# A change to a kernel

A Trainium2 kernel in raw Bass. Each change is traced through the code before it is run; then its result is given, and at the end why.

## The inputs

From the reference program:

~~~python
D_MODEL = 1024
BATCH = 1
SEQ = 1024
DEPTH = 1
DEC_BATCH = 8
DEC_SEQ = 8
PAST_LEN = 1024
PAGE_SIZE = 128
M_HEADS = 4
M_DQK = 128
M_DV = D_MODEL // M_HEADS
M_CHUNK = 64
A_HEADS = 16
A_KV = 4
A_HD = D_MODEL // A_HEADS
A_GROUP = A_HEADS // A_KV
WINDOW = 128
WIN_CACHE = min(WINDOW, PAST_LEN)
D_FF = 4 * D_MODEL
EPS = 1e-6
F_BIAS = 3.0
_SIZES = (M_HEADS * M_DQK, M_HEADS * M_DQK, M_HEADS * M_DV, M_HEADS * M_DV, M_HEADS, M_HEADS,
          A_HEADS * A_HD, A_KV * A_HD, A_KV * A_HD, D_MODEL, D_MODEL)
D_IN = 2 * M_HEADS * M_DQK + 2 * M_HEADS * M_DV + 2 * M_HEADS + A_HEADS * A_HD + 2 * A_KV * A_HD + 2 * D_MODEL
kernel_name = 'hybrid_mlstm_swa_sink_decoder_step'
_drawn_inputs = setup_inputs
def setup_inputs(seed: int = 0) -> dict:
    key = jax.random.key(seed)
    ks = jax.random.split(key, 20)
    nrm = lambda k, shape, scale: jax.random.normal(k, shape, jnp.float32) * scale
    b_i = nrm(ks[9], (DEPTH, M_HEADS), 0.1)
    b_f = F_BIAS + nrm(ks[10], (DEPTH, M_HEADS), 0.5)
    return {
        'x_prompt': nrm(ks[0], (BATCH, SEQ, D_MODEL), 1.0),
        'x_sample': nrm(ks[1], (DEC_BATCH, DEC_SEQ, D_MODEL), 1.0),
        'state_C': nrm(ks[2], (DEPTH, DEC_BATCH, M_HEADS, M_DQK, M_DV), 0.3),
        'state_n': nrm(ks[3], (DEPTH, DEC_BATCH, M_HEADS, M_DQK), 1.0),
        'state_m': jax.random.uniform(ks[4], (DEPTH, DEC_BATCH, M_HEADS), jnp.float32, -1.0, 1.0),
        'cache_k': nrm(ks[5], (DEPTH, DEC_BATCH, WIN_CACHE, A_KV, A_HD), 1.0),
        'cache_v': nrm(ks[6], (DEPTH, DEC_BATCH, WIN_CACHE, A_KV, A_HD), 1.0),
        'norm_attn': 1.0 + nrm(ks[7], (DEPTH, D_MODEL), 0.02),
        'w_in': nrm(ks[8], (DEPTH, D_MODEL, D_IN), D_MODEL ** -0.5),
        'b_gate': jnp.concatenate([b_i, b_f], axis=-1),
        'mlstm_norm': 1.0 + nrm(ks[11], (DEPTH, M_HEADS * M_DV), 0.02),
        'sinks': nrm(ks[12], (DEPTH, A_HEADS), 0.5),
        'w_out': nrm(ks[13], (DEPTH, D_MODEL, D_MODEL), D_MODEL ** -0.5),
        'norm_mlp': 1.0 + nrm(ks[14], (DEPTH, D_MODEL), 0.02),
        'w_up': nrm(ks[15], (DEPTH, D_MODEL, D_FF), D_MODEL ** -0.5),
        'w_down': nrm(ks[16], (DEPTH, D_FF, D_MODEL), D_FF ** -0.5),
        'norm_final': 1.0 + nrm(ks[17], (D_MODEL,), 0.02),
    }
def setup_inputs(seed=0):
    import zlib
    import numpy as np
    out = dict(_drawn_inputs(seed))
    spreads = {}
    factors = {'mlstm_norm': 21.572, 'sinks': 200.0, 'norm_mlp': 9.047, 'norm_final': 23.528}
    for name, (base, spread) in spreads.items():
        noise = np.random.default_rng([zlib.crc32(name.encode()), seed]).standard_normal(out[name].shape)
        drawn = base * np.exp(spread * noise) if base else spread * noise
        out[name] = __import__('jax').numpy.asarray(drawn.astype(out[name].dtype))
    for name, factor in factors.items():
        out[name] = (out[name] * factor).astype(out[name].dtype)
    return out
~~~

## The kernel

This version passes the check below. Parts that the changes do not touch are left out, as marked.

~~~python
from contextlib import ExitStack
import concourse.bass as bass
from concourse import mybir
F32 = mybir.dt.float32
F32R = mybir.dt.float32r
I32 = mybir.dt.int32
ALU = mybir.AluOpType
ACT = mybir.ActivationFunctionType
P = 128
D = 1024
SEQ = 1024
NSEQ = 8
DSEQ = 8
T = SEQ + NSEQ * DSEQ
NT = (T + P - 1) // P
# ... lines 16 to 46 left out
    out = [("v", 0), ("v", 1), ("mk", 0), ("mq", 0), ("v", 2), ("v", 3), ("mk", 1), ("mq", 1)]
    out += [("av",), ("mo", 0, 0), ("ga", 0, 0), ("mo", 0, 1)]
    out += [("ak",)] + [("aq", p, gg) for p in range(2) for gg in range(2)]
    out += [("ga", 0, 1)] + [(kind, 1, gg) for gg in range(2) for kind in ("mo", "ga")]
    out += [("gb", p, gg) for p in range(2) for gg in range(2)]
    out += [("out", cq) for cq in range(4)]
    return out
BLOCKS = block_list()
NPROJ = len(BLOCKS) - 4
NATURAL = ("v", "av", "out")
def n_units(b):
    return NT if BLOCKS[b][0] in NATURAL else 2 * len(CHUNKS)
FIRST_UNIT = [sum(n_units(x) for x in range(b)) for b in range(NPROJ + 1)]
PROJ_UNITS = FIRST_UNIT[NPROJ]
OUT_UNITS = 4 * NT
B_MLP = len(BLOCKS)
RING = 3
SPLIT_AT = 3
WARM = 14
NB = SEQ // P
MASKW = WIN + (2 * NSEQ - 1) * DSEQ
UP_UNITS = 2 * len(CHUNKS)
LAST_UNITS = 2 * NT
DN_ORDER = [NT - 1, 0, 4, 1, 5, 2, 6, 3, 7]
NS = NSEQ * DSEQ
FIRST_ORDER = [(0, 0), (0, 1), (0, 2), (1, 1), (1, 2), (1, 0)]
UP_ORDER = [(0, 1), (0, 2), (1, 1), (1, 2), (0, 0), (1, 0)]
HT = SEQ // 2
HB = HT // P
HD2 = D // 2
LAST = NG - 1
A11, A12, A22, A21, S1, S2, S3, S4 = 0, 1, 2, 3, 3, 4, 5, 6
B11, B12, B21, B22, T1, T2, T3, T4 = range(8)
PLACE = ["P5 0", "P5 1", "P5 2", "P5 3", "P1 0", "N 0", "P1 1", "N 1", "P1 2", "P7 0", "P7 1", "P1 3", "P7 2", "P7 3",
         "P2 0", "P6 0", "P6 1", "P2 1", "P6 2", "P6 3", "P2 2", "P4 0", "P4 1", "P2 3", "P4 2", "P4 3",
         "P3 0", "P3 1", "P3 2", "P3 3"]
BY_POOL = [x for x in PLACE if x[:2] in ("P1", "P2")]
BY_DVE = [x for x in PLACE if x[:2] not in ("P1", "P2")]
DN_UNITS, DN_READS, DN_COPIES = len(PLACE), len(BY_DVE), len(BY_POOL)
BANKS = 8
LAST_BANKS = (4, 5, 6, 7, 2, 3)
def up_unit_of(g, u):
    return (FIRST_ORDER if isinstance(g, int) and g == 0 else UP_ORDER)[u]
def unit_bank(g, u):
    return (0, 1, 2, 3, 6, 7)[u] if isinstance(g, int) and g == 0 else (6, 7, 0, 1, 2, 3)[u]
def hid_parts(g, u):
    tile, c = up_unit_of(g, u)
    c0, cn = CHUNKS[c]
    out = []
    if tile:
        if c0 < SEQ:
            out.append((A12 * HT + c0, c0, min(cn, SEQ - c0)))
    else:
        if c0 < HT:
            out.append((A11 * HT + c0, c0, min(cn, HT - c0)))
        if isinstance(g, int) and g == LAST and c0 + cn > HT:
            lo = max(c0, HT)
            out.append((A21 * HT + lo - HT, lo, min(c0 + cn, SEQ) - lo))
    return tile, out, max(c0 + cn - SEQ, 0)
def tile_of(t):
    return t % NT if t < 2 * NT else DN_ORDER[t % NT]
def units_of(first, last):
    return [(b, u) for b in range(first, last + 1) for u in range(n_units(b))]
def spread(units, slots):
    n, out, at = sum(slots), [], 0
    for k in range(len(slots)):
        upto = -(-len(units) * sum(slots[:k + 1]) // n)
        out.append(units[at:upto])
        at = upto
    return out
# ... lines 117 to 125 stand in the diff
    for x in SLOTS:
        out.append(parts[at:at + len(x)])
        at += len(x)
    return parts[0], out
FILL_ML = [ml_fills(units_of(4, 7), 2), ml_fills(units_of(8, 11), 1)]
def tile_of_step(s):
    return ORDER[s % NT]
def chunks_before(s):
    p, x = divmod(s, NT)
    return p * (NT - 1) + x - (x > SAMPLE_AT)
def samples_before(s):
    p, x = divmod(s, NT)
    return p + (x > SAMPLE_AT)
def pairs_in(x):
    return {SAMPLE_AT: (0, 1)}.get(x, (x - SAMPLE_AT + 1,) if x > SAMPLE_AT else ())
PAIRS = NSEQ
def pairs_before(s):
    p, x = divmod(s, NT)
    return p * PAIRS + sum(len(pairs_in(y)) for y in range(x))
HALF = 2 * NB
FILL_ATT = spread(units_of(15, 23), W_P0 + W_SS + W_P1)
FILL_P0, FILL_SS, FILL_P1 = FILL_ATT[:HALF + 1], FILL_ATT[HALF + 1:-HALF - 1], FILL_ATT[-HALF - 1:]
ATT_FIRST = FIRST_UNIT[15]
ATT_UNITS = [sum(len(x) for x in y) for y in (FILL_P0, FILL_SS, FILL_P1)]
BANK_OF, BANK_BEFORE, _used = [], [], {}
for _n in range(PROJ_UNITS):
    _at = _n - ATT_FIRST
    in_prompt = 0 <= _at < ATT_UNITS[0] or ATT_UNITS[0] + ATT_UNITS[1] <= _at < sum(ATT_UNITS)
    BANK_OF.append(_n % 2 if in_prompt else _n % RING)
    BANK_BEFORE.append(_used.get(BANK_OF[_n]))
    _used[BANK_OF[_n]] = _n
GATES = {}
for _b in range(NPROJ):
    if BLOCKS[_b][0] in ("mo", "ga", "gb"):
        for _u in range(n_units(_b)):
            GATES[_b, _u] = len(GATES)
def layer_kernel(nc, x_prompt, x_sample, state_C, state_n, state_m, cache_k, cache_v, norm_attn, w_in, b_gate,
                 mlstm_norm, sinks, w_out, norm_mlp, w_up, w_down, norm_final,
                 y_prompt, y_sample, p_C, p_n, p_m, p_k, p_v, s_C, s_n, s_m, s_k, s_v):
    xs_flat = x_sample.rearrange("b t d -> (b t) d")
    ys_flat = y_sample.rearrange("b t d -> (b t) d")
    def x_rows(i):
        return x_prompt[0, i * P:(i + 1) * P, :] if i < NT - 1 else xs_flat
    def y_rows(i):
        return y_prompt[0, i * P:(i + 1) * P, :] if i < NT - 1 else ys_flat
    w_in_k = w_in[0].rearrange("(k p) c -> p k c", p=P)
    w_up_k = w_up[0].rearrange("(k p) c -> p k c", p=P)
    w_dn_k = w_down[0].rearrange("(k p) c -> p k c", p=P)
    gate_rows = nc.dram_tensor("gate_rows", (2, MH, T), F32, kind="Internal").ap()
    ends_dram = nc.dram_tensor("ends_dram", (MH, 16), F32, kind="Internal").ap()
    mask_dram = nc.dram_tensor("mask_dram", (DSEQ, MASKW), F32, kind="Internal").ap()
    ctx = ExitStack()
    with ctx:
        def scope_alloc(stack):
            def alloc(name, shape, dt=F32):
                return stack.enter_context(nc.sbuf_tensor(name, shape, dt))
            return alloc
        sb = scope_alloc(ctx)
        def sem(name):
            return ctx.enter_context(nc.semaphore(name))
        bank = [ctx.enter_context(nc.psum_tensor(f"bank{n}", [P, 512], F32)) for n in range(8)]
        ident = sb("ident", [P, P])
        with ExitStack() as s:
            kout = scope_alloc(s)("kout", [P, 2, NKV * HD])
        gain_b = sb("gain_b", [P, D])
        with ExitStack() as s:
            raw = scope_alloc(s)("raw", [P, 2, BLK])
        w_lo = sb("w_lo", [P, 2, BLK], F32R)
        w_hi = sb("w_hi", [P, 2, BLK], F32R)
        xT_hi = sb("xT_hi", [P, KT, T], F32R)
# ... lines 196 to 331 left out
        ml_we = sem("ml_we")
        ml_sw = sem("ml_sw")
        ml_qs = sem("ml_qs")
        ml_kw = sem("ml_kw")
# ... lines 336 to 348 left out
        ml_su = sem("ml_su")
        ml_sc = sem("ml_sc")
# ... lines 351 to 456 left out
        def _(sp):
            def load_block(b):
# ... lines 459 to 480 left out
                else:
                    c0 = {"aq": C_AQ, "mo": C_MO, "ga": C_GA, "gb": C_GB}[kind]
                    _, p, gg = BLOCKS[b]
# ... lines 484 to 527 left out
            def load_bc(s):
                p, i = s // S_PER, tile_of_step(s)
# ... lines 530 to 545 left out
            def store_pair(p, g):
                hh, j = divmod(g, PAIRS // 2)
                h = 2 * p + hh
                sp.wait_ge(ml_sc, PAIRS * p + g + 1)
# ... lines 550 to 553 left out
            def mlstm(p):
                s0 = p * S_PER
                first, slots = FILL_ML[p]
# ... lines 557 to 563 left out
                for x in range(S_PER):
                    if s0 + x + 2 < 2 * S_PER:
                        load_bc(s0 + x + 2)
                    for units in slots[x]:
# ... lines 568 to 583 left out
            def fill(units):
                for b, u in units:
                    if u == 0:
                        load_block(b + 1)
# ... lines 588 to 681 left out
        def _(pe):
# ... lines 683 to 705 left out
                for step in range(3 * KT):
                    (w, x), k = PASSES[step // KT], step % KT
                    if n == 0 and step == KT // 2:
                        pe.wait_ge(w_hi_done, 1)
                    if n == 0 and step == 2 * KT:
                        norm_transposes(1, xn)
                    if u == 0 and step == 2 * KT:
                        pe.wait_ge(w_lo_done, b + 1)
                    if BLOCKS[b][0] in NATURAL:
                        rhs = w_view(w, b, k)
                        out = bank[BANK_OF[n]][0:rows_of(u), 0:WCOLS + 8 if b == 0 else WCOLS]
                        lhsT = x[:, k, cols(u)]
                    else:
                        tile, (c0, cn) = u // 3, CHUNKS[u % 3]
                        lhsT = w_stat(w, b, k, tile)
                        rhs = x[:, k, c0:c0 + cn]
                        out = bank[BANK_OF[n]][:, 0:cn]
                    last = nc.tensor.matmul(out, lhsT, rhs, start=(step == 0), stop=(step == 3 * KT - 1))
                last.then_inc(gemm_a, 1)
            def gate_transposes():
                pe.wait_ge(free_a, NT)
                def part(b, at, tiles, c):
                    for x, i in enumerate(tiles):
                        last = tr(bank[b][0:MH, at + x * P:at + x * P + rows_of(i)],
                                  gnat[0:rows_of(i), i, c:c + MH], rows_of(i))
                    return last
                pe.wait_ge(norm_lo, 2 * NT)
                part(4, 0, range(0, 4), 0).then_inc(gate_tp, 1)
                part(5, 0, range(4, 8), 0).then_inc(gate_tp, 1)
                part(6, 0, [8], 0)
                part(6, 64, [8], MH).then_inc(gate_tp, 1)
                part(7, 0, range(0, 4), MH).then_inc(gate_tp, 1)
                pe.wait_ge(gate_ev, 1)
                part(4, 0, range(4, 8), MH).then_inc(gate_tp, 1)
            def q4_transposes():
                pe.wait_ge(gate_exp, 3)
                pe.wait_ge(gate_ev, 6)
                for b, tiles in ((4, range(0, 4)), (5, range(4, 8)), (6, [8])):
                    for x, i in enumerate(tiles):
                        last = tr(bank[b][0:rows_of(i), x * P:x * P + P], q4[:, cols(i)], P)
                    last.then_inc(gate_q4, 1)
            def ml_scores(s):
                p, i = s // S_PER, tile_of_step(s)
                n = rows_of(i)
                if chunks_before(s):
                    pe.wait_ge(ml_c, chunks_before(s))
                if pairs_before(s):
                    pe.wait_ge(ml_sc, pairs_before(s))
                for hh in range(2):
                    last = tr(bank[4][0:n, hh * P:(hh + 1) * P], mk(p, hh, cols(i)), P)
                last.then_inc(ml_kt, 1)
                for hh in range(2):
                    last = nc.tensor.matmul(bank[5][0:n, hh * P:hh * P + n], mk(p, hh, cols(i)), mq(p, hh, cols(i)),
                                            start=True, stop=True)
                last.then_inc(ml_st, 1)
            def ml_step(s):
                p, i = s // S_PER, tile_of_step(s)
                n = rows_of(i)
                pe.wait_ge(ml_sw, s + 1)
                pe.wait_ge(ml_qs, s + 1)
                if s >= 1:
                    pe.wait_ge(ml_h0, s)
                    pe.wait_ge(ml_h1, s)
                c = (NT - 1) * p + i
                if c:
                    pe.wait_ge(ml_c, c)
                for hh in range(2):
                    last = nc.tensor.matmul(bank[6 + hh][0:n, 0:VA], wgt[0:n, s % 2, hh, 0:n],
                                            vaug[p][0:n, i, hh, :], start=True, stop=(i == 0))
                    if i > 0:
                        last = nc.tensor.matmul(bank[6 + hh][0:n, 0:VA], qs[:, s % 2, hh, 0:n], Cst[:, p, hh, :],
# ... lines 777 to 782 stand in the diff
                last.then_inc(ml_u, 1)
            def ml_sampled(s):
                p, i = s // S_PER, NT - 1
                n = rows_of(i)
                pe.wait_ge(ml_sw, s + 1)
                pe.wait_ge(ml_qs, s + 1)
                pe.wait_ge(ml_h0, s)
                pe.wait_ge(ml_h1, s)
                for hh in range(2):
                    nc.tensor.matmul(bank[6 + hh][0:n, 0:VA], wgt[0:n, s % 2, hh, 0:n], vaug[p][0:n, i, hh, :],
                                     start=True, stop=False)
                for hh in range(2):
                    pe.wait_ge(cin_in[hh], 32 * (p + 1))
                    for j in range(4):
                        for half in range(2):
                            last = nc.tensor.matmul(bank[6 + hh][32 * half:32 * half + 32, 0:VA],
                                                    qz[:, hh, half, 32 * j:32 * j + 32], Cin[:, hh, 4 * half + j, :],
                                                    start=False, stop=(j == 3))
                last.then_inc(ml_n, 1)
# ... lines 802 to 810 stand in the diff
                    pe.wait_ge(ml_sc, PAIRS * p + g)
                for half in range(2):
                    rows = slice(32 * half, 32 * half + 32)
                    last = nc.tensor.matmul(bank[4 + half][:, 0:VA], kwz[rows, hh, j, :], vaug[p][rows, i, hh, :],
                                            start=True, stop=True)
                last.then_inc(ml_su, 1)
            def ml_transposes(s):
                n = rows_of(tile_of_step(s))
                pe.wait_ge(ml_hn, s + 1)
                if s >= 1:
                    pe.wait_ge(ml_te, s)
                for g in range(GRP):
                    last = tr(bank[3][:, g * P:g * P + n],
                              hh_b[0:n, s % 2, g, :, :].rearrange("t h c -> t (h c)"), n)
                last.then_inc(ml_t, 1)
            def mlstm(p):
                pe.wait_ge(free_a, FIRST_UNIT[4 * p + 4])
                pe.wait_ge(gate_nat, 1)
                if p:
                    pe.wait_ge(ones, 1)
                s0 = p * S_PER
                first, slots = FILL_ML[p]
                ml_scores(s0)
                fill(first)
# ... lines 835 to 851 stand in the diff
                        ml_scores(s + 1)
                        fill(slots[x][-1])
                ml_transposes(s0 + NT - 1)
            def at_scores(u):
                i, p, gg = at_unit(u)
                if u >= 2:
                    pe.wait_ge(at_e, u - 1)
                for g in range(2):
                    for qb in range(2):
                        k0, k1 = (64 * qb if i else P), 192 + 64 * qb
                        for half in range(2):
                            at, q = slice(64 * half, 64 * half + 64), slice(64 * qb, 64 * qb + 64)
                            last = nc.tensor.matmul(score_bank(u, half)[q, g * 256 + k0:g * 256 + k1],
                                                    aqT[at, p * GRP + 2 * gg + g, i * P + 64 * qb:i * P + 64 * qb + 64],
                                                    akT[at, p, (i - 1) * P + k0:(i - 1) * P + k1], start=True, stop=True)
                last.then_inc(at_s, 1)
            def at_transposes(u):
                pe.wait_ge(at_p, u + 1)
                if u >= 1:
                    pe.wait_ge(at_pc, u)
                for x in range(GRP):
                    last = tr(bank[6][:, x * P:(x + 1) * P], prob[:, u % 2, x, :], P)
                last.then_inc(at_t, 1)
            def at_values(pair):
                i, p, _ = at_unit(2 * pair)
                if pair == NB:
                    pe.wait_ge(ss_o, NSEQ)
                elif pair:
                    pe.wait_ge(at_o, pair)
                u = 2 * pair + 1
                for kb in range(2):
                    if kb:
                        pe.wait_ge(at_p1, u + 1)
                    elif i:
                        pe.wait_ge(at_p0, prev_count(u))
                    if kb or i:
                        for half in range(2):
                            kv = 2 * p + half
                            out = bank[7][64 * half:64 * half + 64, :].rearrange("d (a c) -> d a c", a=2)
                            last = nc.tensor.matmul(out, avn[:, i - 1 + kb, kv * HD:(kv + 1) * HD],
                                                    pT[:, :, kb, 256 * half:256 * half + 256],
                                                    start=(kb == 0 or i == 0), stop=(kb == 1))
                last.then_inc(at_v, 1)
            def ss_keys(b):
                pe.wait_ge(kc_in[b % 2], 16 * (b // 2 + 1))
                if b >= 1:
                    pe.wait_ge(sk_e, b)
                for p in range(2):
                    last = tr(bank[3][:, p * P:(p + 1) * P], kc[:, b % 2, p * P:(p + 1) * P], P)
                last.then_inc(sk_t, 1)
            def ss_scores(b):
                pe.wait_ge(sk_e, b + 1)
                pe.wait_ge(ss_q, 1)
                if b >= 1:
                    pe.wait_ge(ss_m, b)
                for kv in range(NKV):
                    p, half = divmod(kv, 2)
                    at = slice(64 * half, 64 * half + 64)
                    q = qsmp[at, p, b, :, :].rearrange("c g t -> c (g t)")
                    out = bank[4][32 * kv:32 * kv + 32, :]
                    nc.tensor.matmul(out[:, 0:P], q, kcT[at, b % 2, p, :], start=True, stop=True)
                    last = nc.tensor.matmul(out[:, P:192], q, akT[at, p, SEQ:T], start=True, stop=True)
                last.then_inc(ss_s, 1)
            def ss_transposes(b):
                pe.wait_ge(ss_p, b + 1)
                if b >= 1:
                    pe.wait_ge(ss_te, b)
                tr(bank[5][:, 0:P], sprob[:, b % 2, 0:P], P)
                tr(bank[5][0:64, P:2 * P], sprob[:, b % 2, P:192], P).then_inc(ss_t, 1)
            def ss_values(b):
# ... lines 922 to 977 left out
            def attention():
                pe.wait_ge(ml_te, 2 * S_PER)
                pe.wait_ge(ml_sc, 2 * PAIRS)
# ... lines 981 to 984 left out
            def fill(units):
                for b, u in units:
                    proj_unit(b, u)
# ... lines 988 to 1158 left out
        def _(act):
# ... lines 1160 to 1234 left out
                                                bias=bias[:, :])
                row(row_i, 0, 512, 4, 0, bias_i, 1).then_inc(gate_ev, 1)
                row(row_i, 512, 512, 5, 0, bias_i, 2).then_inc(gate_ev, 1)
                row(row_i, 1024, 64, 6, 0, bias_i, 3).then_inc(gate_ev, 1)
                row(row_f, 1024, 64, 6, 64, bias_f, 3).then_inc(gate_ev, 1)
                row(row_f, 0, 512, 7, 0, bias_f, 4).then_inc(gate_ev, 1)
                row(row_f, 512, 512, 4, 0, bias_f, 5).then_inc(gate_ev, 1)
                act.wait_ge(gate_ev, 6)
                link(nc.scalar.activation(row_t[:, :], row_f[:, :], ACT.Abs))
                link(nc.scalar.activation(row_t[:, :], row_t[:, :], ACT.Exp, scale=-1.0))
                nc.scalar.activation(row_t[:, :], row_t[:, :], ACT.Ln, bias=1.0).then_inc(gate_ln, 1)
            def gate_exps():
                act.wait_ge(gate_arg, 1)
                nc.scalar.activation(row_t[:, :], row_t[:, :], ACT.Exp).then_inc(gate_exp, 1)
                nc.scalar.activation(q4[64:64 + MH, :], row_m[:, :], ACT.Exp, scale=-1.0).then_inc(gate_exp, 1)
                nc.scalar.activation(q4[96:96 + MH, :], row_i[:, :], ACT.Exp).then_inc(gate_exp, 1)
            def ml_weights(s):
                n = rows_of(tile_of_step(s))
                act.wait_ge(ml_wa, s + 1)
                nc.scalar.activation(wgt[0:n, s % 2, :, 0:n], wgt[0:n, s % 2, :, 0:n], ACT.Exp).then_inc(ml_we, 1)
            def ml_keys(s):
                p, i = s // S_PER, tile_of_step(s)
                n = rows_of(i)
                if s == 0:
                    act.wait_ge(gate_nat, 1)
                act.wait_ge(ml_kt, s + 1)
                if s >= 2:
                    act.wait_ge(ml_u, chunks_before(s - 1))
                    if samples_before(s - 1):
                        act.wait_ge(ml_kz, samples_before(s - 1))
                for hh in range(2):
                    ins = nc.scalar.activation(kw[0:n, s % 2, hh, :], bank[4][0:n, hh * P:(hh + 1) * P], ACT.Copy,
                                               scale=nat[0:n, i, 3, 2 * p + hh:2 * p + hh + 1])
                ins.then_inc(ml_kw, 1)
            def ml_second(s):
                n = rows_of(tile_of_step(s))
                act.wait_ge(ml_n, s + 1)
                for hh in range(2):
                    ins = nc.scalar.activation(small[0:n, s % 2, hh:hh + 1], bank[6 + hh][0:n, DV:VA], ACT.Abs)
                ins.then_inc(ml_ab, 1)
                act.wait_ge(ml_rc, s + 1)
                if s >= 2:
                    act.wait_ge(ml_t, s - 1)
                nc.scalar.activation(hh_b[0:n, s % 2, :, 0, :], by_group(bank[6][0:n, 0:DV]), ACT.Copy,
                                     scale=small[0:n, s % 2, 2:3]).then_inc(ml_h0, 1)
                for hh in range(2):
                    act.wait_ge((ml_h0, ml_h1)[hh], s + 1)
                    if s or hh:
                        act.wait_ge(ml_ss, 2 * s + hh)
                    ins = nc.scalar.activation(by_group(hjunk[0:n, :]), hh_b[0:n, s % 2, :, hh, :], ACT.Square,
                                               accum_out=small[0:n, s % 2, 4 + hh:5 + hh])
                    ins.then_inc(ml_ss, 1)
            def ml_third(s):
                p, i = s // S_PER, tile_of_step(s)
                n = rows_of(i)
                act.wait_ge(ml_t, s + 1)
                nc.scalar.activation(hT[:, p * GRP:(p + 1) * GRP, cols(i)], half_view(3, n), ACT.Copy)\
                    .then_inc(ml_te, 1)
            def fill(units):
                for b, u in units:
                    read_unit(b, u)
                    if u in (SPLIT_AT, SPLIT_AT + 1):
                        split(b + 1, u - SPLIT_AT)
            def mlstm_act(p):
                s0 = p * S_PER
                first, slots = FILL_ML[p]
                ml_weights(s0)
                ml_keys(s0)
                fill(first)
                for x in range(NT):
# ... lines 1305 to 1316 stand in the diff
                        fill(slots[x][-1])
                ml_third(s0 + NT - 1)
            def at_exps(u):
                act.wait_ge(at_m, u + 1)
                if u >= 2:
                    act.wait_ge(at_t, u - 1)
                nc.scalar.activation(ast[:, u % 2, 3, :], ast[:, u % 2, 3, :], ACT.Exp)
                for x in range(GRP):
                    g = x % 2
                    ins = nc.scalar.activation(prob[:, u % 2, x, :], score_bank(u, x // 2)[:, g * 256 + P:g * 256 + 256],
                                               ACT.Exp, bias=ast[:, u % 2, 2, x:x + 1], scale=ATT_SCALE,
                                               accum_out=ast[:, u % 2, 4, x:x + 1])
                ins.then_inc(at_e, 1)
            def at_copy(u):
                act.wait_ge(at_t, u + 1)
                if u >= 2:
                    act.wait_ge(at_v, u // 2)
                nc.scalar.activation(pT[:, u % 2, 0, :], bank[6][:, :], ACT.Copy).then_inc(at_pc, 1)
            def at_out(pair):
                i, p, _ = at_unit(2 * pair)
                act.wait_ge(at_v, pair + 1)
                nc.scalar.activation(aqT[:, p * GRP:(p + 1) * GRP, cols(i)], half_view(7, P), ACT.Copy).then_inc(at_o, 1)
            def ss_keys(b):
                act.wait_ge(sk_t, b + 1)
                if b >= 2:
                    act.wait_ge(ss_s, b - 1)
                nc.scalar.activation(kcT[:, b % 2, :, :], bank[3][:, 0:256].rearrange("c (p w) -> c p w", p=2),
                                     ACT.Copy).then_inc(sk_e, 1)
            def ss_exps(b):
                act.wait_ge(ss_m, b + 1)
                nc.scalar.activation(sst[:, b % 2, 3:4], sst[:, b % 2, 3:4], ACT.Exp)
                nc.scalar.activation(sprob[:, b % 2, :], sprob[:, b % 2, :], ACT.Exp, bias=sst[:, b % 2, 2:3],
                                     scale=ATT_SCALE, accum_out=sst[:, b % 2, 4:5]).then_inc(ss_e, 1)
            def ss_pT(b):
                act.wait_ge(ss_t, b + 1)
                if b >= 1:
                    act.wait_ge(ss_v, b)
                nc.scalar.activation(spT[:, 0, :], bank[5][:, 0:P], ACT.Copy)
                nc.scalar.activation(spT[0:64, 1, :], bank[5][0:64, P:2 * P], ACT.Copy).then_inc(ss_te, 1)
            def ss_out(b):
                act.wait_ge(ss_ot, b + 1)
                for half in range(2):
                    at = slice(64 * half, 64 * half + 64)
                    src = bank[7][at, 0:P].rearrange("c (p h r) -> c p h r", p=2, h=2)[:, :, half, :]
                    dst = aqT[at, :, SEQ + b * DSEQ:SEQ + (b + 1) * DSEQ]
                    for p in range(2):
                        ins = nc.scalar.activation(dst[:, p * GRP:(p + 1) * GRP, :],
                                                   src[:, p, :].rearrange("c (g t) -> c g t", g=GRP), ACT.Copy)
                ins.then_inc(ss_o, 1)
            def prompt_act(p, fills):
                u0 = p * HALF
                if p:
                    ss_out(NSEQ - 1)
                at_exps(u0)
                at_exps(u0 + 1)
                fill(fills[0])
                for n in range(HALF):
                    u = u0 + n
                    at_copy(u)
                    if n + 2 < HALF:
                        at_exps(u + 2)
                    fill(fills[n + 1])
                    if n % 2:
                        at_out(u // 2)
            def sampled_act(fills):
                act.wait_ge(ko_t, 2)
                nc.scalar.activation(kout[:, 0, :], bank[5][:, 0:256], ACT.Copy).then_inc(ko_e, 1)
                nc.scalar.activation(kout[0:64, 1, :], bank[6][0:64, 0:256], ACT.Copy).then_inc(ko_e, 1)
                fill(fills[0])
                ss_keys(0)
# ... lines 1387 to 1518 left out
        def _(dve):
# ... lines 1520 to 1596 left out
            def ml_exponents(s):
                p, i = s // S_PER, tile_of_step(s)
# ... lines 1599 to 1604 left out
                    dve.wait_ge(consts, 3)
                mask = causal if n == P else causal8
                for hh in range(2):
                    ins = nc.vector.scalar_tensor_tensor(wgt[0:n, s % 2, hh, 0:n], bc[0:n, s % 2, hh, 0:n],
                                                         nat[0:n, i, 0, 2 * p + hh:2 * p + hh + 1], mask[0:n, 0:n],
                                                         ALU.add, ALU.min)
                ins.then_inc(ml_wa, 1)
            def ml_weigh(s):
                n = rows_of(tile_of_step(s))
                dve.wait_ge(ml_st, s + 1)
                dve.wait_ge(ml_we, s + 1)
                w = wgt[0:n, s % 2, :, 0:n]
                nc.vector.tensor_tensor(w, bank[5][0:n, 0:256].rearrange("s (h t) -> s h t", h=2)[:, :, 0:n], w,
                                        ALU.mult).then_inc(ml_sw, 1)
            def ml_norm(s):
                n = rows_of(tile_of_step(s))
                dve.wait_ge(ml_rs, s + 1)
                for hh in range(2):
                    v = hh_b[0:n, s % 2, :, hh, :]
                    ins = nc.vector.tensor_scalar(v, v, small[0:n, s % 2, 6 + hh:7 + hh], None, ALU.mult)
                ins.then_inc(ml_hn, 1)
            def sampled_states(p, g):
                hh, j = divmod(g, 4)
                dve.wait_ge(ml_su, PAIRS * p + g + 1)
                for half in range(2):
                    b = 4 * half + j
                    v = Cin[:, hh, b, :]
                    ins = nc.vector.scalar_tensor_tensor(v, v, dec[:, 2 * p + hh, 8 + b:9 + b], bank[4 + half][:, 0:VA],
                                                         ALU.mult, ALU.add)
                ins.then_inc(ml_sc, 1)
            def ml_second(s):
                p, i = s // S_PER, tile_of_step(s)
                n = rows_of(i)
                dve.wait_ge(ml_ab, s + 1)
                link(nc.vector.tensor_tensor(small[0:n, s % 2, 2:4], small[0:n, s % 2, 0:2],
                                             nat[0:n, i, 2, 2 * p:2 * p + 2], ALU.max))
                ins = nc.vector.reciprocal(small[0:n, s % 2, 2:4], small[0:n, s % 2, 2:4])
                ins.then_inc(ml_rc, 1)
                dve.wait_ge(ml_rc, s + 1)
                nc.vector.tensor_scalar(hh_b[0:n, s % 2, :, 1, :], by_group(bank[7][0:n, 0:DV]), small[0:n, s % 2, 3:4], None,
                                        ALU.mult).then_inc(ml_h1, 1)
                if i < NT - 1:
                    c = (NT - 1) * p + i
                    dve.wait_ge(ml_u, c + 1)
                    if i == 0:
                        dve.wait_ge(dec_in, 16)
                    else:
                        dve.wait_ge(ml_c, c)
                    for hh in range(2):
                        if i == 0:
                            ins = nc.vector.tensor_copy(Cst[:, p, hh, :], bank[4 + hh][:, 0:VA])
                        else:
                            ins = nc.vector.scalar_tensor_tensor(Cst[:, p, hh, :], Cst[:, p, hh, :],
                                                                 dec[:, 2 * p + hh, i:i + 1], bank[4 + hh][:, 0:VA],
                                                                 ALU.mult, ALU.add)
                    ins.then_inc(ml_c, 1)
            def fill(units):
                for b, u in units:
                    if (b, u) in GATES:
                        gated(b, u)
                    if u in (SPLIT_AT, SPLIT_AT + 1):
                        split(b + 1, u - SPLIT_AT)
            def mlstm_dve(p):
                s0 = p * S_PER
                first, slots = FILL_ML[p]
                ml_exponents(s0)
                ml_weigh(s0)
                fill(first)
                for x in range(NT):
                    s = s0 + x
# ... lines 1675 to 1687 stand in the diff
                        ml_weigh(s + 1)
                        fill(slots[x][-1])
            def at_mask(u):
                i, p, gg = at_unit(u)
                dve.wait_ge(at_s, u + 1)
                if u == 0:
                    dve.wait_ge(consts, 5)
                if u == HALF:
                    dve.wait_ge(ss_v, NSEQ)
                    dve.wait_ge(ss_ot, NSEQ)
                st = ast[:, u % 2]
                later = amask[:, :].bitcast(I32).unsqueeze(1).broadcast_to([P, 2, P])
                def part(half, kb):
                    return score_bank(u, half)[:, :].rearrange("q (g b k) -> q g b k", g=2, b=2)[:, :, kb, :]
                for half in range(2):
                    prev = part(half, 0) if i else nbig[:, :].unsqueeze(2).broadcast_to([P, 2, P])
                    ins = nc.vector.copy_predicated(part(half, 1), later, prev)
                link(ins)
                for half in range(2):
                    ins = nc.vector.tensor_reduce(st[:, 0, 2 * half:2 * half + 2], part(half, 1), mybir.AxisListType.X,
                                                  ALU.max)
                link(ins)
                sk = sink_b[:, :].rearrange("t (v g) -> t v g", g=GRP)[:, 2 * p:2 * p + 2, 2 * gg:2 * gg + 2]
                def by_half(x):
                    return st[:, x, :].rearrange("t (v g) -> t v g", g=2)
                link(nc.vector.scalar_tensor_tensor(by_half(1), by_half(0), ATT_SCALE, sk, ALU.mult, ALU.max))
                nc.vector.tensor_scalar(st[:, 2, :], st[:, 1, :], -1.0, None, ALU.mult)
                nc.vector.tensor_tensor(by_half(3), sk, by_half(1), ALU.subtract).then_inc(at_m, 1)
            def at_divide(u):
                dve.wait_ge(at_e, u + 1)
                st = ast[:, u % 2]
                link(nc.vector.tensor_tensor(st[:, 5, :], st[:, 4, :], st[:, 3, :], ALU.add))
                link(nc.vector.reciprocal(st[:, 5, :], st[:, 5, :]))
                v = prob[:, u % 2, :, :]
                nc.vector.tensor_tensor(v, v, st[:, 5, :].unsqueeze(2).broadcast_to([P, GRP, P]),
                                        ALU.mult).then_inc(at_p, 1)
            def ss_mask(b):
                dve.wait_ge(ss_s, b + 1)
                if b == 0:
                    dve.wait_ge(mask_io, 16 * 17)
                if b >= 2:
                    dve.wait_ge(ss_t, b - 1)
                st = sst[:, b % 2]
                own = WIN + DSEQ * (NSEQ - 1 - b)
                for x, lo, hi, m in ((0, 0, WIN, 0), (5, WIN, WIN + 64, own)):
                    ins = nc.vector.tensor_tensor_reduce(out=sprob[:, b % 2, lo:hi], in0=bank[4][:, lo:hi],
                                                         in1=smask[:, m:m + hi - lo], scale=1.0, scalar=-BIG,
                                                         op0=ALU.add, op1=ALU.max, accum_out=st[:, x:x + 1])
                link(ins)
                link(nc.vector.tensor_tensor(st[:, 0:1], st[:, 0:1], st[:, 5:6], ALU.max))
                link(nc.vector.scalar_tensor_tensor(st[:, 1:2], st[:, 0:1], ATT_SCALE, sink_s[:, :], ALU.mult, ALU.max))
                nc.vector.tensor_scalar(st[:, 2:3], st[:, 1:2], -1.0, None, ALU.mult)
                nc.vector.tensor_tensor(st[:, 3:4], sink_s[:, :], st[:, 1:2], ALU.subtract).then_inc(ss_m, 1)
            def ss_divide(b):
                dve.wait_ge(ss_e, b + 1)
                st = sst[:, b % 2]
                link(nc.vector.tensor_tensor(st[:, 5:6], st[:, 4:5], st[:, 3:4], ALU.add))
                link(nc.vector.reciprocal(st[:, 5:6], st[:, 5:6]))
                v = sprob[:, b % 2, :]
                nc.vector.tensor_scalar(v, v, st[:, 5:6], None, ALU.mult).then_inc(ss_p, 1)
            def ss_gather(b):
                dve.wait_ge(ss_v, b + 1)
                if b >= 1:
                    dve.wait_ge(ss_ot, b)
                if b == 0:
                    link(nc.vector.memset(o2[:, :], 0.0))
                for kv in range(NKV):
                    at = slice(32 * kv, 32 * kv + 32)
                    half = kv % 2
                    ins = nc.vector.tensor_copy(o2[at, 64 * half:64 * half + 64], bank[6][at, 0:HD])
# ... lines 1758 to 2042 left out
        def _(pool):
# ... lines 2044 to 2079 left out
            def ml_query(s):
                p, i = s // S_PER, tile_of_step(s)
# ... lines 2082 to 2097 left out
            def ml_keys(s):
                p = s // S_PER
                n = rows_of(NT - 1)
                pool.wait_ge(ml_kw, s + 1)
# ... lines 2102 to 2109 left out
            def ml_rms(s):
                n = rows_of(tile_of_step(s))
# ... lines 2112 to 2118 left out
            for p in range(2):
                s0 = p * S_PER
                ml_query(s0)
                for x in range(S_PER):
# ... lines 2123 to 2126 left out
                    if x + 1 == SAMPLE_AT:
# ... lines 2128 to 2210 left out
~~~

## The check

Each version is built for the chip and then run in the instruction-level simulator with its race detector on. The run must end, and the outputs must be finite and agree with the reference within bounds. A version can fail by a data race, a semaphore race, a deadlock, NaN or inf, wrong values, a read of memory that it has not written, or a refusal by the build. The simulator fills memory that was never written with NaN and refuses most reads of bytes that still belong to an earlier tile.

## Change 1, to the kernel above

~~~diff
--- before.py
+++ after.py
@@ -117,9 +117,9 @@
 W_P0, W_SS, W_P1 = [3] + [3] * 16, [8] + [4, 2] * NSEQ, [3] + [3] * 16
 ORDER = [0, 1, NT - 1] + list(range(2, NT - 1))
 SAMPLE_AT = ORDER.index(NT - 1)
-SLOTS = [[1, 1, 1] for _ in range(NT)]
+SLOTS = [[2, 1] for _ in range(NT)]
 SLOTS[SAMPLE_AT] = [1, 1, 1, 1]
-SLOTS[NT - 1] = [1, 1]
+SLOTS[NT - 1] = [2]
 def ml_fills(units, first):
     parts = spread(units, [first] + [n for x in SLOTS for n in x])
     out, at = [], 1
@@ -777,6 +777,8 @@
                                                 start=False, stop=True)
                 last.then_inc(ml_n, 1)
                 pe.wait_ge(ml_kw, s + 1)
+                if pairs_before(s + 1):
+                    pe.wait_ge(ml_sc, pairs_before(s + 1))
                 for hh in range(2):
                     last = nc.tensor.matmul(bank[4 + hh][:, 0:VA], kw[0:n, s % 2, hh, :], vaug[p][0:n, i, hh, :],
                                             start=True, stop=True)
@@ -802,9 +804,11 @@
             def ml_pair(s, g):
                 p, i = s // S_PER, NT - 1
                 hh, j = divmod(g, 4)
-                done = chunks_before(s + 1)
+                done = chunks_before(s)
                 if g == 0:
                     pe.wait_ge(ml_kz, p + 1)
+                if tile_of_step(s) != i:
+                    pe.wait_ge(ml_kw, s + 1)
                 if done:
                     pe.wait_ge(ml_c, done)
                 if PAIRS * p + g:
@@ -835,17 +839,18 @@
                 for x in range(NT):
                     s = s0 + x
                     pairs = pairs_in(x)
+                    if x:
+                        ml_transposes(s - 1)
                     if x == SAMPLE_AT:
                         ml_sampled(s)
                     else:
+                        if pairs:
+                            ml_pair(s, pairs[0])
                         ml_step(s)
                     fill(slots[x][0])
-                    if pairs:
+                    if x == SAMPLE_AT:
                         ml_pair(s, pairs[0])
-                    if x:
-                        ml_transposes(s - 1)
-                    fill(slots[x][1])
-                    if x == SAMPLE_AT:
+                        fill(slots[x][1])
                         ml_pair(s, pairs[1])
                         fill(slots[x][2])
                     if x + 1 < NT:
@@ -1305,12 +1310,12 @@
                     s = s0 + x
                     if x + 1 < NT:
                         ml_weights(s + 1)
+                    if x:
+                        ml_third(s - 1)
                     ml_second(s)
                     fill(slots[x][0])
-                    if x:
-                        ml_third(s - 1)
-                    fill(slots[x][1])
                     if x == SAMPLE_AT:
+                        fill(slots[x][1])
                         fill(slots[x][2])
                     if x + 1 < NT:
                         ml_keys(s + 1)
@@ -1675,13 +1680,14 @@
                     pairs = pairs_in(x)
                     if x + 1 < NT:
                         ml_exponents(s + 1)
+                    if pairs and x != SAMPLE_AT:
+                        sampled_states(p, pairs[0])
                     ml_second(s)
                     ml_norm(s)
                     fill(slots[x][0])
-                    if pairs:
+                    if x == SAMPLE_AT:
                         sampled_states(p, pairs[0])
-                    fill(slots[x][1])
-                    if x == SAMPLE_AT:
+                        fill(slots[x][1])
                         sampled_states(p, pairs[1])
                         fill(slots[x][2])
                     if x + 1 < NT:
~~~

### Trace

1. The diff, in order.
- `SLOTS`: ordinary entries go from `[1, 1, 1]` to `[2, 1]`, the last from `[1, 1]` to `[2]`, and the sampled one stays at four entries.
- PE `ml_step`: a wait on `ml_sc` for `pairs_before(s + 1)` is added before the state-update matmuls into banks 4 and 5.
- PE `ml_pair`: `done` becomes `chunks_before(s)`, and a wait on `ml_kw` is added for ordinary tiles. It writes banks 4 and 5.
- PE `mlstm`: `ml_transposes(s - 1)` (bank 3) moves to the front, and the pair of an ordinary step moves before `ml_step(s)`.
- ACT: `ml_third(s - 1)` moves before `ml_second(s)`.
- DVE: `sampled_states` of an ordinary step moves before `ml_second(s)`.

2. Constants. T = 1088, so NT = 9, `ORDER` = [0, 1, 8, 2, 3, 4, 5, 6, 7] and `SAMPLE_AT` = 2. `pairs_in(2)` = (0, 1), `pairs_in(3)` = (2,), and `pairs_in(8)` = (7,). That gives eight pairs, equal to `PAIRS`.

3. Do all three engines consume the same fill slots? An ordinary x uses `slots[x][0]` and `slots[x][-1]`, two entries. x = 2 uses indices 0, 1, 2 and -1. x = 8 uses index 0 alone. The weights still sum to 3, 4 and 2, so `spread` divides by the same total. No unit is skipped or done twice on PE, ACT or DVE.

4. Can the earlier transposes block? At x = 3, p = 0, PE waits `ml_hn` >= 3, which `ml_norm(2)` on DVE supplies in its iteration x = 2, and `ml_te` >= 2, which ACT's `ml_third(1)` supplies in iteration x = 2. ACT then waits `ml_t` >= 3 in `ml_third(2)`, and PE has issued those transposes before `ml_step(3)`. `ml_third(2)` comes before `ml_second(3)`, so no cycle forms. At x = 8 the same pattern holds, with the final transpose and third after the loop.

5. Can the earlier pair block? At s = 3, g = 2, PE waits `ml_kz` >= 1, `ml_kw` >= 4, `ml_c` >= `chunks_before(3)` = 2 and `ml_sc` >= 2. ACT's `ml_keys(3)` is the last item but one of its iteration x = 2, and needs only `ml_kt` >= 4 from `ml_scores(3)` plus earlier counts. DVE gave `ml_c` = 2 in step 1, and `ml_sc` = 2 by `sampled_states(0, 1)` in iteration 2. DVE next waits `ml_su` >= 3, which this pair signals. `ml_step(3)` then waits `ml_sc` >= `pairs_before(4)` = 3, which DVE signals before `ml_second(3)`. At s = 8 the value is 8, met the same way. At p = 1, x = 0, the value is 8, already reached. No hang shows in the printed waits.

6. Are banks 4 and 5 safe after the pair? `ml_step` overwrites them only after `ml_sc` counts the pair's read. `ml_second` on DVE reads the update after `ml_u`. The next `ml_scores(s + 1)` waits `chunks_before(s + 1)` and `pairs_before(s + 1)`. That side closes.

7. Is bank 4 safe before the pair? `ml_scores(3)` wrote the key transposes into bank 4, and ACT's `ml_keys(3)` reads them. The new `pe.wait_ge(ml_kw, s + 1)` waits for 4, exactly that read. Closed.

8. Is bank 5 safe before the pair? `ml_scores(s)` also writes `bank[5][0:n, hh * P:hh * P + n]`. Its reader is DVE's `ml_weigh(s)`: `nc.vector.tensor_tensor(w, bank[5][0:n, 0:256]..., ALU.mult).then_inc(ml_sw, 1)`. The pair writes `bank[4 + half][:, 0:VA]`, so half = 1 lands in bank 5 from column 0 over the same partitions. `pe.wait_ge(ml_sw, s + 1)` stands at the top of `ml_step(s)`, and the pair is now ahead of it.

9. Could another wait carry the order? At s = 3 these are compared with DVE's order in iteration x = 2: `ml_exponents(3)`, `ml_second(2)`, `ml_norm(2)`, fill, `sampled_states(0, 0)`, fill, `sampled_states(0, 1)`, fill, `ml_weigh(3)`, fill.
- `ml_hn` >= 3 comes from `ml_norm(2)`, before the weigh.
- `ml_sc` >= 2 comes from the second `sampled_states`, before the weigh.
- `ml_c` >= 2 is earlier still.
- `ml_kw` >= 4 comes from ACT, whose `ml_keys(3)` has no wait on `ml_sw`.
- `ml_kz` >= 1 concerns the sampled tile.
At s = 4, `ml_sc` >= 3, `ml_c` >= 3 and `ml_hn` >= 4 all come from DVE work of iteration 3, before `ml_weigh(4)`. At s = 8 the same holds.

10. Could the fills supply it? PE's `fill(slots[x - 1][-1])` stands between `ml_scores(s)` and the pair. In p = 0 these are blocks 4 to 7, of kinds v, mk and mq, none of them in `GATES`, so DVE has no gate work on them. DVE's weight splits occur at units 3 and 4 of a block and serve the next block. They might order a step at a block boundary, but cannot order all six ordinary pair steps. The opening waits of `proj_unit` are left out. The printed ACT fill order contains nothing waiting on `ml_sw`.

11. The sampled step x = 2 still issues `ml_sampled` before its pairs, with its `ml_sw` wait. Its pair 0 count, `chunks_before(2)` = 2, equals the former `chunks_before(3)` = 2. Only ordinary steps are exposed.

12. What follows from the overlap? TensorE may write bank 5 while VectorE reads the scores. The Trainium skill's PSUM page says that two engines on one bank and quadrant at once collide, and that the hardware does not arbitrate. Even without overlap in time, nothing orders the scores' read before the overwrite. Wrong weights could follow, but the unordered access is met first.

13. Forecast: slots, counts and the `ml_kw` guard hold, and no deadlock appears. Bank 5 at s = 3 is written by `ml_pair(3, 2)` with no order after the read in `ml_weigh(3)`, and the race detector should report that.

Verdict before the run: it fails with a data race (chance of passing: 7 in 100).

### Result

The version failed with a data race.

~~~text
PsumBankConflict: PSUM bank conflict (core 0): PE WRITE(bank5) and the earlier DVE READ(bank5) both use PSUM bank 5, partitions 0-31, and nothing orders them: the earlier instruction is DVE instruction #105 and engine PE is only synchronized with DVE instructions through #104.
Prior Instruction I-9893 : DVE TensorTensor wait:S[ml_we]>=4 out=[dt.float32@wgt_set+256:[[512, 128], [1, 256]]] in=[dt.float32@bank5_set:[[512, 128], [1, 256]], dt.float32@wgt_set+256:[[512, 128], [1, 256]]] op=AluOpType.mult  update:S[ml_sw]++1
Current Instruction I-1821 :  PE Matmult out=[dt.float32@bank5_set:[[512, 128], [1, 257]]] in=[dt.float32@vaug0_set+152144:[[4626, 32], [1, 257]], dt.float32@kwz_set+33024:[[1024, 32], [1, 128]]] start_tensor_calc=True stop_tensor_calc=True tile_size=(32, 128) tile_position=(32, 0)  update:S[ml_su]++1
~~~

## Trying a fix

Step 8 found this fault. DVE instruction #105, the TensorTensor that waits for `ml_we` >= 4, is `ml_weigh(3)` reading bank5. The PE Matmult that updates `ml_su` is the half = 1 matmul of `ml_pair(3, 2)`, synchronized only through #104. The pair needs `ml_sw` >= s + 1.

~~~diff
--- before.py
+++ after.py
@@ -810,4 +810,5 @@
                 if tile_of_step(s) != i:
                     pe.wait_ge(ml_kw, s + 1)
+                    pe.wait_ge(ml_sw, s + 1)
                 if done:
                     pe.wait_ge(ml_c, done)
~~~

`ml_weigh(s)` increments `ml_sw` after its bank 5 read, so the wait orders every ordinary pair after it. No cycle should form: the weigh needs `ml_scores(s)` and `ml_weights(s)`, both issued before the pair, and stands on DVE ahead of `sampled_states`. The next increment needs `ml_scores(s + 1)`, later on PE. The `ml_kw` wait covers bank 4. The remaining risk is a second fault in left-out lines, such as Pool's order or the slot consumers. Chance of passing: 88 in 100.

The patched version passed the check.

The pass confirms that the wait closes the reported race and adds no deadlock in the simulator; the patched version was not run on a chip. It cures the fault: the pair still goes before `ml_step(s)`. It gives up any overlap of the pair with `ml_weigh(s)`, for the half = 0 matmul into bank 4 too. No other printed place needs the same wait; the forecast's risk in left-out lines did not show.

## Why change 1 failed

The deciding rule is in the message: both accesses use one bank and "nothing orders them". Before the change, the pair followed `ml_step(s)`, whose `ml_sw` wait protected bank 5. The Trainium skill's PSUM page adds that colliding accesses can give wrong data. A chip is therefore exposed whenever timing makes the two overlap, or the write lands before the read; not run.

The trace in hindsight. The forecast was right, and steps 8 and 9 decided it. One detail is false: step 5 lists `ml_kz` >= 1 among the waits of PE at s = 3, g = 2, and step 9 repeats it, but `pe.wait_ge(ml_kz, p + 1)` stands under `if g == 0:`, so this pair does not issue it. The verdict does not depend on it. Step 10 rests partly on left-out lines: the bodies of `read_unit` and `split` and the opening waits of `proj_unit` are not printed, so its statement that fills "cannot order all six" steps was a guess. The failing run settles that doubt for s = 3 only; the later steps have no message of their own, though the added wait covers them all. The patched version's pass supports the finding in step 5 that the new order does not deadlock in the simulator.

To carry over. When a matmul group is moved ahead of another on the same queue, list every PSUM bank it writes and the last reader of each, and check that each of those reads is still ordered before the write, for example by a wait on the reader's own count or on the count of a later engine instruction (not a nop) of the reader's engine. A wait for bank 4's ACT reader says nothing about bank 5's DVE reader.
